# A change to a kernel

A Trainium2 kernel in Tile. Each change is traced through the code before it is run; then its result is given, and at the end why.

## The inputs

From the reference program:

~~~python
D_MODEL = 1024
BATCH = 1
SEQ = 1024
DEPTH = 1
DEC_BATCH = 8
DEC_SEQ = 4
PAST_LEN = 8192
PAGE_SIZE = 128
EPS = 1e-6
A_HEADS = D_MODEL // 256
A_DK = 128
A_DV = 128
A_QK_W = A_HEADS * A_DK
A_V_W = A_HEADS * A_DV
A_CONV = 4
A_CONV_CH = 2 * A_QK_W + A_V_W
A_CHUNK = 64
A_IN = A_CONV_CH + A_V_W + 2 * A_HEADS
B_N = 64
B_HEADS = D_MODEL // 128
B_W = B_HEADS * B_N
B_DECAY_LORA = 64
B_AAA_LORA = 64
B_GATE_LORA = 128
B_LN_EPS = 64e-5
B_IN = 3 * B_W + B_DECAY_LORA + B_AAA_LORA + B_GATE_LORA
C_WIDTH = D_MODEL // 2
C_BLOCKS = 8
C_BLOCK = C_WIDTH // C_BLOCKS
C_CONV = 4
C_POW = 8.0
C_IN = 2 * C_WIDTH
N_BRANCH = 3
BRANCH_W = A_V_W
G_IN = N_BRANCH * D_MODEL
N_IN = A_IN + B_IN + C_IN + G_IN
D_FF = 4 * D_MODEL
kernel_name = 'hybrid_gdn_rwkv7_rglru_decode_step'
_first_inputs = setup_inputs
_narrow_inputs = setup_inputs
~~~

The reference program's inputs, by name, type and shape:

~~~text
x_prompt: float32 [1, 1024, 1024]
x_sample: float32 [8, 4, 1024]
state_a_S: float32 [1, 8, 4, 128, 128]
state_a_conv: float32 [1, 8, 3, 1536]
state_b_S: float32 [1, 8, 8, 64, 64]
state_b_shift: float32 [1, 8, 1, 1792]
state_c_h: float32 [1, 8, 512]
state_c_conv: float32 [1, 8, 3, 512]
norm1_g: float32 [1, 1024]
w_in: float32 [1, 1024, 7944]
a_conv_w: float32 [1, 4, 1536]
a_A_log: float32 [1, 4]
a_dt_bias: float32 [1, 4]
a_norm_g: float32 [1, 128]
b_mu: float32 [1, 1792]
b_w0: float32 [1, 512]
b_w_up: float32 [1, 64, 512]
b_a0: float32 [1, 512]
b_a_up: float32 [1, 64, 512]
b_g_up: float32 [1, 128, 512]
b_k_k: float32 [1, 512]
b_k_a: float32 [1, 512]
b_r_k: float32 [1, 8, 64]
b_ln_w: float32 [1, 512]
b_ln_b: float32 [1, 512]
c_conv_w: float32 [1, 4, 512]
c_conv_b: float32 [1, 512]
c_wa: float32 [1, 8, 64, 64]
c_ba: float32 [1, 512]
c_wx: float32 [1, 8, 64, 64]
c_bx: float32 [1, 512]
c_L: float32 [1, 512]
w_branch: float32 [1, 3, 512, 1024]
w_out: float32 [1, 1024, 1024]
norm2_g: float32 [1, 1024]
w_up: float32 [1, 1024, 4096]
w_down: float32 [1, 4096, 1024]
final_norm_g: float32 [1024]
~~~

## The kernel

This version passes the check below. Parts that the changes do not touch are left out, as marked.

~~~python
from contextlib import ExitStack
import numpy as np
import concourse.bass as bass
import concourse.tile as tile
from concourse import mybir
F32 = mybir.dt.float32
F32R = mybir.dt.float32r
I32 = mybir.dt.int32
AXX = mybir.AxisListType.X
AF = mybir.ActivationFunctionType
ALU = mybir.AluOpType
PSUM = bass.MemoryType.PSUM
D = 1024
T0 = 1024
NB = 8
NS = 4
TS = NB * NS
# ... lines 18 to 21 left out
SEG = 256
EPS = 1e-6
GN_EPS = 64e-5
DECAY_C = float(np.exp(-0.5))
# ... lines 26 to 67 left out
NP_ = _pcols()
# ... lines 69 to 73 left out
def _consts():
# ... lines 75 to 91 left out
    lo = (q[:, None] // 16 % 2 == 1) & (c32[None, :] // 16 == 0)
# ... lines 93 to 130 left out
def pack(i):
# ... lines 132 to 143 left out
    P = np.zeros((128, NP_), np.float32)
# ... lines 145 to 172 left out
    lo = np.zeros((128, 3, 512), np.float32)
# ... lines 174 to 201 left out
def unpack(r):
    y = r["yT"].transpose(2, 1, 0).reshape(NT, D)
    ac = r["o_ac"].transpose(2, 1, 0).reshape(27, 1536)
    bs = r["o_bs"].transpose(2, 1, 0).reshape(9, 1792)
    ch = r["o_ch"].transpose(2, 1, 0).reshape(9, 512)
# ... lines 207 to 216 left out
class K:
# ... lines 218 to 220 left out
        self.V, self.A, self.P, self.T, self.S = (tc.nc.vector, tc.nc.scalar, tc.nc.gpsimd, tc.nc.tensor, tc.nc.sync)
        self.n = 0
        self.lo_eng = tc.nc.vector
    def pool(self, name, bufs=1, side=None, psum=False):
# ... lines 225 to 230 left out
    def tile(self, pool, shape, tag, bufs=None, dt=F32):
        self.n += 1
        kw = {} if bufs is None else {"bufs": bufs}
        return pool.tile(list(shape), dt, name=f"{tag}_{self.n}", tag=tag, **kw)
    def c(self, name, rows=128):
        if name in self.fill:
            return self.fill[name][:rows]
        o, n = CCOL[name]
        return self.con[:rows, o:o + n]
    def p(self, name, k=0):
        o, _ = PCOL[name]
        return self.par[:, o + k:o + k + 1]
    def d(self, name, k=0):
        t = self.der[name]
        return t[:, k:k + 1]
    def weights(self, src):
        his, los = [], []
        for q in range(2):
# ... lines 249 to 251 left out
            lo = self.tile(self.wp, [128, 4, 128], "wlo", self.wb[1], F32R)
# ... lines 253 to 259 left out
    def mm3(self, ps, whi, wlo, xhi, xlo, ks, start, stop):
        T = self.T
# ... lines 262 to 267 left out
    def gemm(self, src, xhi, xlo, evac, order=((0, 0), (1, 0), (0, 1), (1, 1), (2, 0), (2, 1))):
        hi, lo = self.weights(src)
# ... lines 270 to 278 left out
    def gemm_half(self, src, xhi, xlo, evac, groups=range(NG)):
        hi, lo = self.weights(src)
# ... lines 281 to 289 left out
    def padded(self, name, hist, state, tag, bufs, gemm=None):
# ... lines 291 to 309 left out
def build(tc, ap):
    nc = tc.nc
    with ExitStack() as ctx:
        k = K(tc, ctx, ap)
        V, A, P, T, S = k.V, k.A, k.P, k.T, k.S
# ... lines 315 to 318 left out
        k.pr = pr_cm.__enter__()
# ... lines 320 to 325 left out
        k.par = cp.tile([128, NP_], F32, name="par")
# ... lines 327 to 332 left out
        scr = {}
        scr["y"] = tc.dram_tile([3, 4, 128, NT], F32, name="scr_y")
        scr["t"] = tc.dram_tile([3, 8, 128, NT], F32, name="scr_t")
        zwb, zwa = 1 + T0 + NB * 5, 3 + T0 + NB * 7
        scr["l"] = tc.dram_tile([128, 2, NT], F32, name="scr_l")
        scr["zb"] = [tc.dram_tile([128, 3, zwb], F32, name=f"scr_zb{s}") for s in range(4)]
# ... lines 339 to 355 left out
        with k.pool("n1", side="right") as np_:
# ... lines 357 to 375 left out
                        (V if e == "V" else P).tensor_tensor(out=sq, in0=xg[:, j], in1=xg[:, j], op=ALU.mult)
# ... lines 377 to 410 left out
            def start_gemm(g):
                for i, nm in enumerate(START):
                    ps = k.gps()
                    hi, lo = wts[nm]
# ... lines 415 to 428 left out
        def par(name):
            o, n = PCOL[name]
            return k.par[:, o:o + n]
        V.tensor_scalar(out=der("omu", 14), in0=par("bmu"), scalar1=-1.0, scalar2=1.0, op0=ALU.mult, op1=ALU.add)
        V.tensor_scalar(out=der("hw0", 4), in0=par("bw0"), scalar1=0.5, scalar2=None, op0=ALU.mult)
        V.tensor_scalar(out=der("ha0", 4), in0=par("ba0"), scalar1=0.5, scalar2=None, op0=ALU.mult)
        V.tensor_scalar(out=der("hang", 1), in0=par("ang"), scalar1=0.5, scalar2=None, op0=ALU.mult)
        V.tensor_scalar(out=der("oka", 4), in0=par("bka"), scalar1=-1.0, scalar2=1.0, op0=ALU.mult, op1=ALU.add)
        V.tensor_scalar(out=der("hba", 4), in0=par("cba"), scalar1=0.5, scalar2=None, op0=ALU.mult)
        V.tensor_scalar(out=der("hbx", 4), in0=par("cbx"), scalar1=0.5, scalar2=None, op0=ALU.mult)
        t1, t2 = der("t1", 4), der("t2", 4)
        A.activation(out=t1, in_=par("cL"), func=AF.Abs)
        A.activation(out=t1, in_=t1, func=AF.Exp, scale=-1.0)
        A.activation(out=t1, in_=t1, func=AF.Ln, bias=k.c("one"))
        V.tensor_scalar(out=t2, in0=par("cL"), scalar1=-1.0, scalar2=0.0, op0=ALU.mult, op1=ALU.max)
        V.tensor_tensor(out=t1, in0=t1, in1=t2, op=ALU.add)
        V.tensor_scalar(out=der("cs", 4), in0=t1, scalar1=-4.0, scalar2=None, op0=ALU.mult)
        V.tensor_scalar(out=der("ncs", 4), in0=t1, scalar1=4.0, scalar2=None, op0=ALU.mult)
        A.activation(out=der("nea", 1), in_=par("alog"), func=AF.Exp)
        V.tensor_scalar(out=k.der["nea"], in0=k.der["nea"], scalar1=-1.0, scalar2=None, op0=ALU.mult)
        mp_cm = k.pool("bc", side="right")
        mp = mp_cm.__enter__()
        ps_cm = k.pool("pseq", psum=True)
        pq = ps_cm.__enter__()
        def big(n=NT):
            return k.tile(mp, [128, n], "a4", 6)
        def rps(fam="r"):
            return k.tile(k.pr, [128, 512], "r" + fam, 2)
        def k1(shape=(128, SEG), tag="k1", bufs=6):
            return k.tile(mp, shape, tag, bufs)
# ... lines 459 to 473 left out
        SEGS = [(SEG * i, SEG) for i in range(T0 // SEG)] + [(T0, TS)]
        def window(w, seg, hist):
            t0, n = seg
            if t0 == T0:
                sv = w[:, :NB * (hist + NS)].rearrange("p (b w) -> p b w", b=NB)
                return lambda j: sv[:, :, j:j + NS]
            return lambda j: w[:, j:j + n]
# ... lines 481 to 490 left out
        A.activation(out=t, in_=ya, func=AF.Abs)
        A.activation(out=t, in_=t, func=AF.Exp, scale=-1.0)
        A.activation(out=t, in_=t, func=AF.Ln, bias=k.c("one"))
        V.scalar_tensor_tensor(out=t, in0=ya, scalar=0.0, in1=t, op0=ALU.max, op1=ALU.add)
        V.tensor_scalar(out=t, in0=t, scalar1=k.d("nea"), scalar2=None, op0=ALU.mult)
        V.tensor_tensor_scan(out=glt, data0=m128, data1=t, initial=0.0, op0=ALU.mult, op1=ALU.add)
# ... lines 497 to 499 left out
        for b0, nb in ((0, 4), (4, 4), (8, 1)):
# ... lines 501 to 508 left out
        ps = k.tile(k.pr, [128, 4, 128], "rr", 2)
# ... lines 510 to 514 left out
        V.tensor_tensor(out=glm, in0=k.c("gls", 32).rearrange("p (b h) -> p b h", b=8),
                        in1=gla[:32, 8:9].to_broadcast([32, 8, 4]), op=ALU.mult)
# ... lines 517 to 519 left out
        A.activation(out=glb.rearrange("p b h -> p (b h)"), in_=ps[:, 2, 0:32], func=AF.Exp)
        sc = c2.tile([128, 7, 9, 4], F32, name="sc")
        tg = c2.tile([128, 9, 4], F32, name="tg")
        for r, bs in ((128, slice(0, 8)), (32, slice(8, 9))):
# ... lines 524 to 533 left out
        A.activation(out=egl, in_=gla[:, 0:8], func=AF.Exp)
        def shift(wf, ci, seg, dst, tmpt):
            A.activation(out=as_(tmpt, seg), in_=wf(0), func=AF.Copy, scale=k.p("bmu", ci))
            V.scalar_tensor_tensor(out=as_(dst, seg), in0=wf(1), scalar=k.d("omu", ci), in1=as_(tmpt, seg),
                                   op0=ALU.mult, op1=ALU.add)
        def bchunk(name, ci):
            z, sv = zst[name] if name in zst else k.padded(name, 1, st_bs[:, ci], "z", 2)
            P.tensor_copy(o_bs[:, ci, 0:1], z[:, T0:T0 + 1])
            P.tensor_copy(o_bs[:, ci, 1:], sv[:, :, NS])
            return z
        FULL = ((0, T0), (T0, TS))
        def lora_in(name, ci):
            z = bchunk(name, ci)
            dst, t_ = big(), big()
# ... lines 548 to 551 left out
        A.activation(out=lg, in_=lg, func=AF.Tanh, scale=0.5)
        V.tensor_scalar(out=lg, in0=lg, scalar1=0.5, scalar2=0.5, op0=ALU.mult, op1=ALU.add)
        S.dma_start(scr["l"][:, 1], lg)
        lw = lora_in("xwa", 12)
        A.activation(out=lw[0:64], in_=lw[0:64], func=AF.Tanh)
        S.dma_start(scr["l"][:, 0], lw)
        sp_cm.__exit__(None, None, None)
        cw = k.tile(mp, [128, 2, 4, 128], "GM", 1)
        S.dma_start(cw, ap["cw"])
        def c_in(i):
# ... lines 562 to 564 left out
            for seg in FULL:
                wf = window(z[:, wcols(seg, 3)], seg, 3)
# ... lines 567 to 603 left out
        cur = c_in(0)
        for i in range(4):
            nxt = c_in(i + 1) if i < 3 else None
            c_scan(i, *cur)
            cur = nxt
        mp_cm.__exit__(None, None, None)
        mp_cm = k.pool("mid", side="right")
        mp = mp_cm.__enter__()
# ... lines 612 to 635 left out
        Q = [slice(32 * i, 32 * i + 32) for i in range(4)]
        def expand(out, x, mask, nb, q):
            V.tensor_tensor(out=out.rearrange("p b (q c) -> p b q c", q=q), in0=x.unsqueeze(2).to_broadcast([128, nb, q, x.shape[2]]),
                            in1=mask.unsqueeze(1).unsqueeze(3).to_broadcast([128, nb, q, x.shape[2]]), op=ALU.mult)
        def tri32(fam, nb, l_of, transposed, u16):
            tl = lambda nm: k.tile(mp, [128, 4 if fam == "r" else 2, 32], nm + fam, 1)[:, :nb]
            w = lambda a: a.rearrange("p b c -> p (b c)")
            XT, X = tl("ixt"), tl("ix")
            expand(XT, u16, k.c("h2"), nb, 2)
            V.transpose(out=w(X), in_=w(XT))
            ps = rps(fam)
            psv = ps[:, :nb * 32].rearrange("p (b c) -> p b c", b=nb)
            for b in range(nb):
                for i in range(4):
                    T.matmul(psv[Q[i], b], l_of(i, b), (X if transposed else XT)[Q[i], b], start=True, stop=True)
            y = tl("iy")
            V.tensor_tensor(out=y, in0=psv, in1=k.c("lo16" if transposed else "nup16").unsqueeze(1).to_broadcast([128, nb, 32]), op=ALU.mult)
            ps = rps(fam)
            psv = ps[:, :nb * 32].rearrange("p (b c) -> p b c", b=nb)
            for b in range(nb):
                for i in range(4):
                    if transposed:
                        T.matmul(psv[Q[i], b], y[Q[i], b], XT[Q[i], b], start=True, stop=True)
                    else:
                        T.matmul(psv[Q[i], b], X[Q[i], b], y[Q[i], b], start=True, stop=True)
            V.tensor_tensor(out=XT, in0=psv, in1=XT, op=ALU.add)
# ... lines 662 to 720 stand in the diff
                        T.matmul(ps[H[h], b:b + 1], tt[H[h], 64 * b:64 * b + 64], k.c("ones")[H[h], 0:1], start=True, stop=True)
                rk2 = k.tile(mp, [128, 4], "rk2", 2)
# ... lines 723 to 755 stand in the diff
                    psv = ps[:, :nb * 128].rearrange("p (b c) -> p b c", b=nb)
                    for b in range(nb):
                        T.matmul(psv[:, b], BK[H[h], b].rearrange("p j t -> p (j t)"), AR[H[h], b].rearrange("p j t -> p (j t)"),
                                 start=True, stop=True)
                    V.tensor_tensor(out=GM[:, h, 0:nb], in0=psv,
                                    in1=k.c("gms" if samp else "gm").unsqueeze(1).to_broadcast([128, nb, 128]), op=ALU.mult)
                BT = k1([128, 4, 128], "BT", 2)
                ps = rps()
                for b in range(nb):
                    T.transpose(ps[:, 128 * b:128 * b + 128], BK[:, b].rearrange("p j t -> p (j t)"), k.c("ident"))
                A.copy(BT[:, 0:nb], ps[:, :nb * 128].rearrange("p (b c) -> p b c", b=nb))
                M = k.tile(mp, [128, 4, 64], "im", 2)[:, :nb]
                for h in range(2):
                    V.tensor_tensor(out=M[H[h]], in0=GM[H[h], h, 0:nb, 0:64],
# ... lines 770 to 775 stand in the diff
                    expand(W, u16, k.c("d4"), nb, 4)
                else:
                    X, XT, y = tri32("r", nb, lambda i, b: M[Q[i], b, 32 * (i % 2):32 * (i % 2) + 32], True, u16)
                    expand(W, XT, k.c("d2"), nb, 2)
                    ps = rps()
                    psv = ps[:, :nb * 32].rearrange("p (b c) -> p b c", b=nb)
# ... lines 782 to 796 stand in the diff
                    for h in range(2):
                        T.matmul(psv[H[h], b], GM[H[1 - h], h, b, 0:64], UV[H[1 - h], b, h], start=True, stop=True)
                VT = k1([128, 4, 64], "VT", 2)
# ... lines 800 to 868 stand in the diff
                mv = k.tile(mp, [128, 2, 4], "mv", 2)[:, :, :nb]
                V.tensor_reduce(out=mv[:, 0], in_=O, axis=AXX, op=ALU.add)
                V.tensor_scalar(out=mv[:, 0], in0=mv[:, 0], scalar1=1.0 / 64, scalar2=None, op0=ALU.mult)
                V.tensor_tensor(out=O, in0=O, in1=mv[:, 0].unsqueeze(2).to_broadcast([128, nb, 64]), op=ALU.subtract)
                A.square(sq, O)
                V.tensor_reduce(out=mv[:, 1], in_=sq, axis=AXX, op=ALU.add)
                V.tensor_scalar(out=mv[:, 1], in0=mv[:, 1], scalar1=1.0 / 64, scalar2=GN_EPS, op0=ALU.mult, op1=ALU.add)
                rs = rsqrt(mv[:, 1], [128, nb], "r")
                V.tensor_tensor(out=O, in0=O, in1=rs.unsqueeze(2).to_broadcast([128, nb, 64]), op=ALU.mult)
                ps = k.tile(pq, [128, 512], "sr", 1)
                for b in range(nb):
# ... lines 880 to 889 stand in the diff
                if ci is not None:
                    store_tail(o_ac[:, ci], z, sv, 3)
                S.dma_start(scr["za"][h][:, j], z[:, 0:zwa])
            return dict(h=h, St=None)
        def gdn_seg(R, seg):
            h = R["h"]
            if True:
                t0, n0 = seg
                samp = t0 == T0
                nb = 1 if samp else SEG // 128
                n = 32 if samp else 128
                zw = k.tile(mp, [128, 4, SEG + 3], "zwa", 1)
                wc_ = wcols(seg, 3)
                nw = wc_.stop - wc_.start
                S.dma_start(zw[:, :, :nw], scr["za"][h][:, :, wc_])
                gr = k.tile(mp, [128, SEG], "gr", 1)
                S.dma_start(gr[:, :n0], scr["g"][h:h + 1, t0:t0 + n0].to_broadcast([128, n0]))
                kq = k.tile(mp, [128, 2, SEG], "kq", 2)
                vv = k.tile(mp, [128, SEG], "vv", 1)
                zg = k.tile(mp, [128, SEG], "zg", 2)
                for j, ci in enumerate((4 + h, h, 8 + h)):
                    wf = window(zw[:, j, :nw], seg, 3)
                    a3 = as_(kq[:, j] if j < 2 else vv, seg)
                    A.activation(out=a3, in_=wf(0), func=AF.Copy, scale=k.p("acw", ci))
                    for w_ in range(1, 4):
                        V.scalar_tensor_tensor(out=a3, in0=wf(w_), scalar=k.p("acw", 12 * w_ + ci), in1=a3, op0=ALU.mult, op1=ALU.add)
                    if j == 1:
                        E = k.tile(mp, [128, 2, SEG], "E", 1)
                        A.activation(out=E[:, :, :n0], in_=kq[:, :, :n0], func=AF.Tanh, scale=0.5)
                        V.scalar_tensor_tensor(out=kq[:, :, :n0], in0=E[:, :, :n0], scalar=1.0, in1=kq[:, :, :n0],
                                               op0=ALU.add, op1=ALU.mult)
                zf = window(zw[:, 3, :nw], seg, 3)(3)
# ... lines 922 to 927 left out
                kv = k.tile(mp, [128, 2, 2, 128], "kv", 2)
# ... lines 929 to 944 left out
                bs = slice(t0 // 128, t0 // 128 + nb)
# ... lines 946 to 949 left out
                for b in range(nb):
                    blk = t0 // 128 + b
                    lk = slice(128 * b, 128 * b + n)
                    tk = slice(t0 + 128 * b, t0 + 128 * b + n)
# ... lines 954 to 956 left out
                    ar = k.tile(mp, [128, 2, 128], "ar", 2)
# ... lines 958 to 960 left out
                    A.activation(out=ar[:n, 0, :n], in_=ar[:n, 0, :n], func=AF.Exp, bias=sc[:n, 4, blk, h:h + 1])
                    A.activation(out=ar[:n, 1, :n], in_=ar[:n, 1, :n], func=AF.Exp, bias=sc[:n, 5, blk, h:h + 1])
# ... lines 963 to 965 left out
                if samp:
# ... lines 967 to 970 left out
                St = R["St"]
                TT = k.tile(mp, [128, 2, 128], "TT", 2)
                if samp:
                    V.tensor_tensor(out=TT[:32, 0, 0:32].rearrange("p (q c) -> p q c", q=2),
                                    in0=u16[:, 0].unsqueeze(1).to_broadcast([32, 2, 16]),
                                    in1=k.c("d4", 32)[:, 0:2].unsqueeze(2).to_broadcast([32, 2, 16]), op=ALU.mult)
                else:
                    X, XT, y = tri32("g", nb, lambda i, b: LA[Q[i], b, 0, 32 * i:32 * i + 32], False, u16)
                    expand(TT, XT, k.c("q4"), nb, 4)
                    X64 = k.tile(mp, [64, 2, 64], "x64", 1)
                    V.tensor_tensor(out=X64.rearrange("p b (q c) -> p b q c", q=2), in0=X[0:64].unsqueeze(2).to_broadcast([64, nb, 2, 32]),
                                    in1=k.c("d2", 64).unsqueeze(1).unsqueeze(3).to_broadcast([64, nb, 2, 32]), op=ALU.mult)
                    ps = rps("g")
                    psv = ps[:, :nb * 32].rearrange("p (b c) -> p b c", b=nb)
                    for b in range(nb):
                        for a in (0, 2):
                            T.matmul(psv[Q[a], b], LA[Q[a + 1], b, 0, 32 * a:32 * a + 32], XT[Q[a + 1], b], start=True, stop=True)
                    A.mul(y[Q[0]], psv[Q[0]], -1.0)
                    A.mul(y[Q[2]], psv[Q[2]], -1.0)
                    ps = rps("g")
                    psv = ps[:, :nb * 32].rearrange("p (b c) -> p b c", b=nb)
                    for b in range(nb):
# ... lines 993 to 1001 stand in the diff
                    y64 = k.tile(mp, [64, 2, 64], "y64", 1)
                    A.mul(y64, ps[0:64, 0:64 * nb].rearrange("p (b c) -> p b c", b=nb), -1.0)
                    ps = rps("g")
                    for b in range(nb):
                        T.matmul(ps[0:64, 64 * b:64 * b + 64], X64[:, b], y64[:, b], start=True, stop=True)
                    A.copy(TT[0:64, 0:nb, 64:128], ps[0:64, 0:64 * nb].rearrange("p (b c) -> p b c", b=nb))
                oa = k.tile(mp, [128, 2, 128], "oa", 1)
                oss = k.tile(mp, [128, 2], "oss", 2)
                if samp:
                    S0s = k.tile(mp, [128, NB, 128], "S0", 1)
                    S.dma_start(S0s, ap["st_aS"][h])
                for b in range(nb):
                    blk = t0 // 128 + b
                    lk = slice(128 * b, 128 * b + n)
                    if not samp:
                        p1 = k.tile(pq, [128, 512], "sg", 1)
                    first = blk == 0
                    tm = k.tile(mp, [128, 128], "gtm", 1)
                    qs = k.tile(mp, [128, 128], "gqs", 1)
                    if samp:
                        pz = k.tile(pq, [128, 512], "sg", 1)
                        pzv = pz[:, 0:64].rearrange("p (j b t) -> p j b t", j=2, b=NB)
                        for bb in range(NB):
                            T.matmul(pzv[:, :, bb], S0s[:, bb], kq[:, :, 4 * bb:4 * bb + 4], start=True, stop=True)
                        zT = k.tile(mp, [128, 2, 32], "gzT", 1)
                        V.tensor_copy(zT.rearrange("p j t -> p (j t)"), pz[:, 0:64])
                        p1 = k.tile(pq, [128, 512], "sg", 1)
                        for j in range(2):
                            T.transpose(p1[:32, 128 * j:128 * j + 128], zT[:, j], k.c("ident"))
                    elif not first:
                        for j in range(2):
                            T.matmul(p1[:, 128 * j:128 * j + 128], kq[:, j, lk], St, start=True, stop=True)
                    if first:
                        tmv = kv[:, 1, b]
                    else:
                        V.scalar_tensor_tensor(out=tm[:n], in0=p1[:n, 0:128], scalar=sl[:, 1, b:b + 1], in1=kv[:n, 1, b],
                                               op0=ALU.mult, op1=ALU.add)
                        A.activation(out=qs[:n], in_=p1[:n, 128:256], func=AF.Copy, scale=sc[:n, 0, blk, h:h + 1])
                        tmv = tm[:n]
# ... lines 1041 to 1046 stand in the diff
                    else:
                        V.tensor_tensor(out=oa[:n, b], in0=p1[:n, 384:512], in1=qs[:n], op=ALU.add)
                    osq = k.tile(mp, [128, 128], "jk", 1)
                    A.activation(out=osq[:n], in_=oa[:n, b], func=AF.Square, accum_out=oss[:n, b:b + 1])
                    if samp:
                        P.tensor_tensor(out=S0s, in0=S0s, in1=glb[:, :, h:h + 1].to_broadcast([128, NB, 128]), op=ALU.mult)
                        for q in range(2):
                            ux = k.tile(mp, [128, 4, 128], "ux", 1)[:32]
                            P.tensor_tensor(out=ux, in0=u[:32].unsqueeze(1).to_broadcast([32, 4, 128]),
                                            in1=k.c("ubm", 32)[:, 4 * q:4 * q + 4].unsqueeze(2).to_broadcast([32, 4, 128]), op=ALU.mult)
                            p2 = k.tile(pq, [128, 512], "sg", 1)
                            T.matmul(p2, kv[:32, 0, b], ux.rearrange("p b c -> p (b c)"), start=True, stop=True)
                            sf = S0s[:, 4 * q:4 * q + 4].rearrange("p b c -> p (b c)")
                            V.tensor_tensor(out=sf, in0=p2, in1=sf, op=ALU.add)
# ... lines 1061 to 1067 stand in the diff
                        else:
                            V.scalar_tensor_tensor(out=Sn, in0=St, scalar=egl[:, blk, h:h + 1], in1=p2[:, 0:128], op0=ALU.mult, op1=ALU.add)
                        St = Sn
                        if blk == 7:
                            S.dma_start(ap["o_aS"][h], St)
                R["St"] = St
                yield
                V.tensor_scalar(out=oss[:n, :nb], in0=oss[:n, :nb], scalar1=1.0 / 128, scalar2=None, op0=ALU.mult)
                V.scalar_tensor_tensor(out=oss[:n, :nb], in0=ss[:, 1], scalar=128.0 * EPS, in1=oss[:n, :nb], op0=ALU.mult, op1=ALU.add)
                rs = rsqrt(oss[:n, :nb], [n, nb], "o")
                ps = k.tile(pq, [128, 512], "sg", 1)
                for b in range(nb):
                    A.activation(out=oa[:n, b], in_=oa[:n, b], func=AF.Copy, scale=rs[:, b:b + 1])
                    T.transpose(ps[:, 128 * b:128 * b + n], oa[:n, b], k.c("ident", n)[:, :n])
# ... lines 1082 to 1097 stand in the diff
        mp_cm.__exit__(None, None, None)
        mg_cm = k.pool("mrg", side="left")
        mg = mg_cm.__enter__()
        yp_cm = k.pool("yp", side="left")
        yp = yp_cm.__enter__()
        def load_y(n):
            hi, lo = [], []
            for j in range(4):
                yr = k.tile(yp, [128, NT], "yr", 1)
                S.dma_start(yr, scr["y"][n, j])
# ... lines 1108 to 1111 left out
                A.copy(a, yr)
                V.tensor_tensor(out=b, in0=yr, in1=a.bitcast(F32), op=ALU.subtract)
                hi.append(a)
                lo.append(b)
            return hi, lo
        yc = load_y(2)
        def gate(n, c):
            tz = k.tile(k.zp, [128, NT], "z", 2)
            def evg(g, ps):
                A.activation(out=tz[:, gl(g)], in_=ps, func=AF.Tanh, scale=0.5)
            k.gemm_in(f"g{n}_{c}", evg)
            S.dma_start(scr["t"][n, c], tz)
# ... lines 1124 to 1259 left out
~~~

## The check

Each version is built for the chip and then run in the instruction-level simulator with its race detector on. The run must end, and the outputs must be finite and agree with the reference within bounds. A version can fail by a data race, a semaphore race, a deadlock, NaN or inf, wrong values, a read of memory that it has not written, or a refusal by the build. The simulator fills memory that was never written with NaN and refuses most reads of bytes that still belong to an earlier tile. Tile gives a tile its slot at its first write; tiles of one tag take their slots in the order in which the code first writes them, while other ready work may be reordered; a deadlock over slots is found when the kernel is built.

## Change 1, to the kernel above

~~~diff
--- before.py
+++ after.py
@@ -662,59 +662,79 @@
             V.transpose(out=w(X), in_=w(XT))
             return X, XT, tl("iz")
         H = [slice(0, 64), slice(64, 128)]
-        def rwkv_gemm(s):
-            for j, (nm, ci) in enumerate((("br", s), ("bk", 4 + s), ("bv", 8 + s))):
-                z = bchunk(f"{nm}{s}", ci)
-                S.dma_start(scr["zb"][s][:, j], z[:, 0:zwb])
-            lo = k.tile(mp, [128, 3, 128], "lora", 1)
-            S.dma_start(lo, ap["lora"][s])
-            return dict(s=s, lora=lo, N=None)
+        def rwkv_gemm(s2):
+            lo = k.tile(mp, [128, 2, 3, 128], "lora", 1)
+            for i in range(2):
+                s = 2 * s2 + i
+                for j, (nm, ci) in enumerate((("br", s), ("bk", 4 + s), ("bv", 8 + s))):
+                    z = bchunk(f"{nm}{s}", ci)
+                    S.dma_start(scr["zb"][s][:, j], z[:, 0:zwb])
+                S.dma_start(lo[:, i], ap["lora"][s])
+            return dict(s2=s2, lora=lo, N=None)
         def rwkv_seg(R, seg):
-            s, lora = R["s"], R["lora"]
+            s2, lora = R["s2"], R["lora"]
             if True:
                 t0, n = seg
                 samp = t0 == T0
-                nb, tl = (1, 32) if samp else (SEG // 64, 64)
+                nb, tl, w = (2, 32, 64) if samp else (4, 64, 128)
                 tk = slice(t0, t0 + n)
-                f = lambda a: a[:, :n]
-                ch = lambda a: a[:, :n].rearrange("p (c t) -> p c t", t=tl)
-                zw = k.tile(mp, [128, 3, SEG + 1], "zwb", 1)
+                pr = lambda a, i: a[:, w * i:w * i + n]
+                ch = lambda a: a[:, :nb * 64].rearrange("p (c t) -> p c t", t=64)[:, :, 0:tl]
+                ii = lambda a: a[:, :2 * w].rearrange("p (i t) -> p i t", i=2)[:, :, 0:n]
+                pad = lambda a: P.memset(a[:, :nb * 64].rearrange("p (c t) -> p c t", t=64)[:, :, 32:64], 0.0)
+                pc = lambda nm: par(nm)[:, 2 * s2:2 * s2 + 2].unsqueeze(2).to_broadcast([128, 2, n])
+                zw = k.tile(mp, [128, 2, 3, SEG // 2 + 1], "zwb", 1)
                 wc_ = wcols(seg, 1)
                 nw = wc_.stop - wc_.start
-                S.dma_start(zw[:, :, :nw], scr["zb"][s][:, :, wc_])
-                wf = [window(zw[:, j, :nw], seg, 1) for j in range(3)]
-                ll = k.tile(mp, [128, 2, SEG], "ll", 1)
+                for i in range(2):
+                    S.dma_start(zw[:, i, :, :nw], scr["zb"][2 * s2 + i][:, :, wc_])
+                ll = k.tile(mp, [128, 2, SEG // 2], "ll", 1)
                 S.dma_start(ll[:, :, :n], scr["l"][:, :, tk])
+                def shifted(j, dst, tmp):
+                    for i in range(2):
+                        shift(window(zw[:, i, j, :nw], seg, 1), 4 * j + 2 * s2 + i, seg, pr(dst, i), pr(tmp, i))
                 AR = k1([128, 4, 2, 64], "AR", 2)
                 BK = k1([128, 4, 2, 64], "BK", 1)
                 if samp:
                     for a in (AR, BK):
-                        P.memset(a[:, 0, :, 32:64], 0.0)
+                        P.memset(a[:, 0:nb, :, 32:64], 0.0)
                 ar = lambda j: AR[:, 0:nb, j, 0:tl]
                 ps = rps()
-                T.matmul(ps[:, 0:n], lora[:, 0], ll[:, 0, :n], start=True, stop=True)
-                T.matmul(ps[:, 256:256 + n], lora[:, 1], ll[:, 0, :n], start=True, stop=True)
                 WA = k1([128, 2, SEG], "WA", 1)
-                A.activation(out=WA[:, 0, :n], in_=ps[:, 0:n], func=AF.Tanh, scale=0.5, bias=k.d("hw0", s))
-                A.activation(out=WA[:, 1, :n], in_=ps[:, 256:256 + n], func=AF.Tanh, scale=0.5, bias=k.d("ha0", s))
-                A.activation(out=WA[:, :, :n], in_=WA[:, :, :n], func=AF.Copy, scale=0.5, bias=0.5)
+                for j, bias in ((0, "hw0"), (1, "ha0")):
+                    for i in range(2):
+                        T.matmul(pr(ps[:, 256 * j:256 * j + 256], i), lora[:, i, j], ll[:, 0, :n], start=True, stop=True)
+                    for i in range(2):
+                        A.activation(out=pr(WA[:, j], i), in_=pr(ps[:, 256 * j:256 * j + 256], i), func=AF.Tanh, scale=0.5,
+                                     bias=k.d(bias, 2 * s2 + i))
                 lgd, av = WA[:, 0], WA[:, 1]
+                if samp:
+                    for a in (lgd, av):
+                        A.activation(out=ch(a), in_=ch(a), func=AF.Copy, scale=0.5, bias=0.5)
+                else:
+                    A.activation(out=WA, in_=WA, func=AF.Copy, scale=0.5, bias=0.5)
                 G = k1()
-                V.tensor_tensor_scan(out=f(G), data0=k.c("m4" if samp else "m64"), data1=f(lgd), initial=0.0,
-                                     op0=ALU.mult, op1=ALU.add)
-                V.tensor_tensor(out=f(lgd), in0=f(G), in1=f(lgd), op=ALU.subtract)
-                A.activation(out=f(lgd), in_=f(lgd), func=AF.Exp, scale=-DECAY_C)
+                if samp:
+                    for i in range(2):
+                        V.tensor_tensor_scan(out=pr(G, i), data0=k.c("m4"), data1=pr(lgd, i), initial=0.0, op0=ALU.mult, op1=ALU.add)
+                else:
+                    V.tensor_tensor_scan(out=G, data0=k.c("m64"), data1=lgd, initial=0.0, op0=ALU.mult, op1=ALU.add)
+                V.tensor_tensor(out=ch(lgd), in0=ch(G), in1=ch(lgd), op=ALU.subtract)
+                A.activation(out=ch(lgd), in_=ch(lgd), func=AF.Exp, scale=-DECAY_C)
                 ei, eg = k1(), G
-                A.activation(out=f(ei), in_=f(G), func=AF.Exp, scale=DECAY_C)
-                A.activation(out=f(eg), in_=f(G), func=AF.Exp, scale=-DECAY_C)
-                wc = k.tile(mp, [128, 8], "wc", 2)
-                P.tensor_copy(wc[:, 0:NB if samp else nb], eg[:, 3:32:4] if samp else eg[:, 63::64])
+                A.activation(out=ch(ei), in_=ch(G), func=AF.Exp, scale=DECAY_C)
+                A.activation(out=ch(eg), in_=ch(G), func=AF.Exp, scale=-DECAY_C)
+                wc = k.tile(mp, [128, 16], "wc", 2)
+                if samp:
+                    P.tensor_copy(wc.rearrange("p (i b) -> p i b", i=2), ch(eg)[:, :, 3:32:4])
+                else:
+                    P.tensor_copy(wc[:, 0:nb], eg[:, 63::64])
                 zk, kk, tt = k1(), k1(), k1()
-                shift(wf[1], 4 + s, seg, zk, tt)
-                A.activation(out=f(kk), in_=f(zk), func=AF.Copy, scale=k.p("bkk", s))
+                shifted(1, zk, tt)
+                V.tensor_tensor(out=ii(kk), in0=ii(zk), in1=pc("bkk"), op=ALU.mult)
                 if samp:
-                    P.memset(tt[:, 32:64], 0.0)
-                A.square(f(tt), f(kk))
+                    pad(tt)
+                A.square(ch(tt), ch(kk))
                 ps = rps()
                 for b in range(nb):
                     for h in range(2):
@@ -723,33 +743,24 @@
                 V.tensor_scalar(out=rk2[:, :nb], in0=ps[:, 0:nb], scalar1=EPS, scalar2=None, op0=ALU.add)
                 V.reciprocal(out=rk2[:, :nb], in_=rk2[:, :nb])
                 V.scalar_tensor_tensor(out=ar(0), in0=ch(kk), scalar=-1.0, in1=ch(lgd), op0=ALU.mult, op1=ALU.mult)
-                V.tensor_tensor(out=f(kk), in0=f(kk), in1=f(av), op=ALU.mult)
-                A.activation(out=f(av), in_=f(av), func=AF.Identity, scale=k.p("bka", s), bias=k.d("oka", s))
-                V.tensor_tensor(out=f(zk), in0=f(zk), in1=f(av), op=ALU.mult)
+                V.tensor_tensor(out=ch(kk), in0=ch(kk), in1=ch(av), op=ALU.mult)
+                for i in range(2):
+                    A.activation(out=pr(av, i), in_=pr(av, i), func=AF.Identity, scale=k.p("bka", 2 * s2 + i), bias=k.d("oka", 2 * s2 + i))
+                V.tensor_tensor(out=ch(zk), in0=ch(zk), in1=ch(av), op=ALU.mult)
                 for src, j in ((kk, 0), (zk, 1)):
                     for h in range(2):
                         V.tensor_tensor(out=BK[H[h], 0:nb, j if h == 0 else 1 - j, 0:tl], in0=ch(src)[H[h]], in1=ch(ei)[H[h]], op=ALU.mult)
-                zr, zv = k1(), k1(tag="zv", bufs=2)
-                shift(wf[0], s, seg, zr, tt)
+                zr, zv = k1(tag="zr", bufs=2), k1(tag="zv", bufs=2)
+                shifted(0, zr, tt)
                 V.tensor_tensor(out=ar(1), in0=ch(zr), in1=ch(eg), op=ALU.mult)
-                V.scalar_tensor_tensor(out=f(zr), in0=f(zr), scalar=k.p("brk", s), in1=f(zk), op0=ALU.mult, op1=ALU.mult)
-                shift(wf[2], 8 + s, seg, zv, tt)
-                UV = k1([128, 4, 2, 64], "UV", 2)
-                if samp:
-                    P.memset(zv[:, 32:64], 0.0)
+                V.tensor_tensor(out=ii(zr), in0=ii(zr), in1=pc("brk"), op=ALU.mult)
+                V.tensor_tensor(out=ch(zr), in0=ch(zr), in1=ch(zk), op=ALU.mult)
+                shifted(2, zv, tt)
                 ps = rps()
-                for b in range(nb):
-                    for h in range(2):
-                        T.matmul(ps[H[1 - h], 64 * b:64 * b + 64], zv[H[h], 64 * b:64 * b + 64], k.c("eye64")[H[h]], start=True, stop=True)
-                pv4 = ps[:, :nb * 64].rearrange("p (b c) -> p b c", b=nb)
-                A.copy(UV[64:128, 0:nb, 0], pv4[64:128])
-                A.copy(UV[0:64, 0:nb, 1], pv4[0:64])
-                ps = rps()
-                T.matmul(ps[:, 0:n], k.c("bones"), f(zr), start=True, stop=True)
-                T.matmul(ps[:, 256:256 + n], lora[:, 2], ll[:, 1, :n], start=True, stop=True)
-                V.tensor_tensor(out=f(zv), in0=ps[:, 0:n], in1=f(zv), op=ALU.mult)
+                for i in range(2):
+                    T.matmul(pr(ps[:, 256:512], i), lora[:, i, 2], ll[:, 1, :n], start=True, stop=True)
                 og = k1(tag="og", bufs=2)
-                A.copy(f(og), ps[:, 256:256 + n])
+                A.copy(ch(og), ch(ps[:, 256:512]))
                 GM = k.tile(mp, [128, 2, 4, 128], "GM", 2)
                 for h in range(2):
                     ps = rps()
@@ -770,6 +781,23 @@
                                     in1=rk2[H[h], :nb].unsqueeze(2).to_broadcast([64, nb, 64]), op=ALU.mult)
                 u16 = inv16("r", M.rearrange("p b (q c) -> p b q c", q=4), k.c("d4"), nb, 128, False)
                 yield
+                UV = k1([128, 4, 2, 64], "UV", 1)
+                if samp:
+                    pad(zv)
+                ps = rps()
+                for b in range(nb):
+                    for h in range(2):
+                        T.matmul(ps[H[1 - h], 64 * b:64 * b + 64], zv[H[h], 64 * b:64 * b + 64], k.c("eye64")[H[h]], start=True, stop=True)
+                pv4 = ps[:, :nb * 64].rearrange("p (b c) -> p b c", b=nb)
+                A.copy(UV[64:128, 0:nb, 0], pv4[64:128])
+                A.copy(UV[0:64, 0:nb, 1], pv4[0:64])
+                ps = rps()
+                if samp:
+                    for i in range(2):
+                        T.matmul(pr(ps, i), k.c("bones"), pr(zr, i), start=True, stop=True)
+                else:
+                    T.matmul(ps[:, 0:256], k.c("bones"), zr, start=True, stop=True)
+                V.tensor_tensor(out=ch(zv), in0=ch(ps), in1=ch(zv), op=ALU.mult)
                 W = k.tile(mp, [128, 4, 64], "invr", 2)[:, :nb]
                 N = R["N"]
                 if samp:
@@ -782,15 +810,15 @@
                     for b in range(nb):
                         for a in (0, 2):
                             T.matmul(psv[Q[a + 1], b], M[Q[a], b, 32:64], X[Q[a], b], start=True, stop=True)
-                    A.copy(y[Q[1]], psv[Q[1]])
-                    A.copy(y[Q[3]], psv[Q[3]])
+                    V.tensor_copy(y[Q[1]], psv[Q[1]])
+                    V.tensor_copy(y[Q[3]], psv[Q[3]])
                     ps = rps()
                     psv = ps[:, :nb * 32].rearrange("p (b c) -> p b c", b=nb)
                     for b in range(nb):
                         for a in (0, 2):
                             T.matmul(psv[Q[a], b], y[Q[a + 1], b], XT[Q[a + 1], b], start=True, stop=True)
-                    A.copy(W[Q[0], :, 32:64], psv[Q[0]])
-                    A.copy(W[Q[2], :, 32:64], psv[Q[2]])
+                    V.tensor_copy(W[Q[0], :, 32:64], psv[Q[0]])
+                    V.tensor_copy(W[Q[2], :, 32:64], psv[Q[2]])
                 ps = rps()
                 psv = ps[:, :nb * 64].rearrange("p (b c) -> p b c", b=nb)
                 for b in range(nb):
@@ -800,69 +828,75 @@
                 A.copy(VT[:, 0:nb], psv)
                 O = k1([128, 4, 64], "k3", 2)[:, :nb]
                 if samp:
-                    N0s = k.tile(mp, [128, NB, 64], "S0", 1)
-                    S.dma_start(N0s, ap["st_bS"][s])
-                    zT = k.tile(mp, [128, 2, 64], "zT", 1)
+                    N0s = k.tile(mp, [128, 2, NB, 64], "S0", 1)
+                    zT = k.tile(mp, [128, 2, 2, 64], "zT", 1)
                     P.memset(zT, 0.0)
                     pz = k.tile(pq, [128, 512], "sr", 1)
-                    pzv = pz[:, 0:64].rearrange("p (j b t) -> p j b t", j=2, b=NB)
-                    for bb in range(NB):
-                        for h in range(2):
-                            T.matmul(pzv[H[h], :, bb], N0s[H[h], bb], AR[H[h], 0, :, 4 * bb:4 * bb + 4], start=True, stop=True)
-                    V.tensor_copy(zT[:, :, 0:32], pz[:, 0:64].rearrange("p (j t) -> p j t", j=2))
-                for b in range(nb):
+                    for i in range(2):
+                        S.dma_start(N0s[:, i], ap["st_bS"][2 * s2 + i])
+                        pzv = pz[:, 64 * i:64 * i + 64].rearrange("p (j b t) -> p j b t", j=2, b=NB)
+                        for bb in range(NB):
+                            for h in range(2):
+                                T.matmul(pzv[H[h], :, bb], N0s[H[h], i, bb], AR[H[h], i, :, 4 * bb:4 * bb + 4], start=True, stop=True)
+                    V.tensor_copy(zT[:, :, :, 0:32], pz[:, 0:128].rearrange("p (i j t) -> p i j t", i=2, j=2))
+                first = N is None and not samp
+                for b in range(nb // 2):
+                    c = lambda i: (nb // 2) * i + b
+                    bs = slice(b, nb, nb // 2)
                     p1 = k.tile(pq, [128, 512], "sr", 1)
-                    first = N is None and not samp
+                    v1 = lambda q: p1[:, 128 * q:128 * q + 128].rearrange("p (i c) -> p i c", i=2)
+                    ih = [(i, H[h], h) for i in range(2) for h in range(2)]
                     if first:
-                        tm = VT[:, b]
+                        tm = VT[:, bs]
                     else:
-                        tm = k.tile(mp, [128, 64], "tm", 2)
-                        for h in range(2):
-                            r = H[h]
+                        tm = k.tile(mp, [128, 2, 64], "tm", 2)
+                        for i, r, h in ih:
                             if samp:
-                                T.matmul(p1[r, 0:64], zT[r, 0], k.c("eye64")[r], start=True, stop=True)
+                                T.matmul(v1(0)[r, i], zT[r, i, 0], k.c("eye64")[r], start=True, stop=True)
                             else:
-                                T.matmul(p1[r, 0:64], AR[r, b, 0], N[r], start=True, stop=True)
-                        V.tensor_tensor(out=tm, in0=p1[:, 0:64], in1=VT[:, b], op=ALU.add)
-                    for h in range(2):
-                        T.matmul(p1[H[h], 64:128], W[H[h], b], tm[H[h]], start=True, stop=True)
-                    V.tensor_scalar(out=UV[0:64, b, 0], in0=p1[0:64, 64:128], scalar1=rk2[0:64, b:b + 1], scalar2=None, op0=ALU.mult)
-                    A.activation(out=UV[64:128, b, 1], in_=p1[64:128, 64:128], func=AF.Copy, scale=rk2[64:128, b:b + 1])
-                    for h in range(2):
-                        r = H[h]
+                                T.matmul(v1(0)[r, i], AR[r, c(i), 0], N[r, i], start=True, stop=True)
+                        V.tensor_tensor(out=tm, in0=v1(0), in1=VT[:, bs], op=ALU.add)
+                    for i, r, h in ih:
+                        T.matmul(v1(1)[r, i], W[r, c(i)], tm[r, i], start=True, stop=True)
+                    V.tensor_tensor(out=UV[0:64, bs, 0], in0=v1(1)[0:64], in1=rk2[0:64, bs].unsqueeze(2).to_broadcast([64, 2, 64]), op=ALU.mult)
+                    V.tensor_tensor(out=UV[64:128, bs, 1], in0=v1(1)[64:128], in1=rk2[64:128, bs].unsqueeze(2).to_broadcast([64, 2, 64]), op=ALU.mult)
+                    if not samp:
+                        for i, r, h in ih:
+                            T.matmul(v1(2)[r, i], BT[:, c(i), 64 * h:64 * h + 64], UV[:, c(i), h], start=True, stop=True)
+                    for i, r, h in ih:
                         if samp:
-                            T.matmul(p1[r, 192:256], zT[r, 1], k.c("eye64")[r], start=True, stop=False)
+                            T.matmul(v1(3)[r, i], zT[r, i, 1], k.c("eye64")[r], start=True, stop=False)
                         elif not first:
-                            T.matmul(p1[r, 192:256], AR[r, b, 1], N[r], start=True, stop=False)
-                        T.matmul(p1[r, 192:256], GM[:, h, b, 64:128], UV[:, b, h], start=first, stop=True)
-                    A.copy(O[:, b], p1[:, 192:256])
+                            T.matmul(v1(3)[r, i], AR[r, c(i), 1], N[r, i], start=True, stop=False)
+                        T.matmul(v1(3)[r, i], GM[:, h, c(i), 64:128], UV[:, c(i), h], start=first, stop=True)
+                    A.copy(O[:, bs], v1(3))
                     if samp:
-                        p2 = k.tile(pq, [128, 512], "sr", 1)
-                        for q in range(2):
-                            ux = k.tile(mp, [128, 2, 4, 64], "ux", 1)
-                            for h in range(2):
-                                P.tensor_tensor(out=ux[:, h], in0=UV[:, b, h].unsqueeze(1).to_broadcast([128, 4, 64]),
-                                                in1=k.c("uvm")[:, 4 * q:4 * q + 4].unsqueeze(2).to_broadcast([128, 4, 64]), op=ALU.mult)
-                            for h in range(2):
-                                T.matmul(p2[H[h], 256 * q:256 * q + 256], BT[:, b, 64 * h:64 * h + 64],
-                                         ux[:, h].rearrange("p b c -> p (b c)"), start=True, stop=True)
-                        nf = N0s.rearrange("p b c -> p (b c)")
-                        V.tensor_tensor(out=nf, in0=p2, in1=nf, op=ALU.add)
-                        P.tensor_tensor(out=N0s, in0=N0s, in1=wc[:, 0:NB].unsqueeze(2).to_broadcast([128, NB, 64]), op=ALU.mult)
-                        S.dma_start(ap["o_bSs"][s], N0s)
+                        for i in range(2):
+                            p2 = k.tile(pq, [128, 512], "sr", 1)
+                            for q in range(2):
+                                ux = k.tile(mp, [128, 2, 4, 64], "ux", 1)
+                                for h in range(2):
+                                    P.tensor_tensor(out=ux[:, h], in0=UV[:, i, h].unsqueeze(1).to_broadcast([128, 4, 64]),
+                                                    in1=k.c("uvm")[:, 4 * q:4 * q + 4].unsqueeze(2).to_broadcast([128, 4, 64]), op=ALU.mult)
+                                for h in range(2):
+                                    T.matmul(p2[H[h], 256 * q:256 * q + 256], BT[:, i, 64 * h:64 * h + 64],
+                                             ux[:, h].rearrange("p b c -> p (b c)"), start=True, stop=True)
+                            nf = N0s[:, i].rearrange("p b c -> p (b c)")
+                            V.tensor_tensor(out=nf, in0=p2, in1=nf, op=ALU.add)
+                            P.tensor_tensor(out=N0s[:, i], in0=N0s[:, i], in1=wc[:, 8 * i:8 * i + 8].unsqueeze(2).to_broadcast([128, NB, 64]), op=ALU.mult)
+                            S.dma_start(ap["o_bSs"][2 * s2 + i], N0s[:, i])
                     else:
-                        for h in range(2):
-                            T.matmul(p1[H[h], 128:192], BT[:, b, 64 * h:64 * h + 64], UV[:, b, h], start=True, stop=True)
-                        Nn = k.tile(mp, [128, 64], "N", 2)
+                        Nn = k.tile(mp, [128, 2, 64], "N", 2)
+                        wcb = wc[:, bs].unsqueeze(2).to_broadcast([128, 2, 64])
                         if first:
-                            V.tensor_scalar(out=Nn, in0=p1[:, 128:192], scalar1=wc[:, b:b + 1], scalar2=None, op0=ALU.mult)
+                            V.tensor_tensor(out=Nn, in0=v1(2), in1=wcb, op=ALU.mult)
                         else:
-                            Nw = k.tile(mp, [128, 64], "Nw", 2)
-                            A.activation(out=Nw, in_=N, func=AF.Copy, scale=wc[:, b:b + 1])
-                            V.scalar_tensor_tensor(out=Nn, in0=p1[:, 128:192], scalar=wc[:, b:b + 1], in1=Nw, op0=ALU.mult, op1=ALU.add)
-                        N = Nn
+                            V.tensor_tensor(out=Nn, in0=v1(2), in1=N, op=ALU.add)
+                            V.tensor_tensor(out=Nn, in0=Nn, in1=wcb, op=ALU.mult)
+                        N, first = Nn, False
                         if t0 + 64 * b == T0 - 64:
-                            S.dma_start(ap["o_bS"][s], N)
+                            for i in range(2):
+                                S.dma_start(ap["o_bS"][2 * s2 + i], N[:, i])
                 R["N"] = N
                 yield
                 sq = k1([128, 4, 64], "k3", 2)[:, :nb]
@@ -880,10 +914,12 @@
                     for h in range(2):
                         T.matmul(ps[H[h], 64 * b:64 * b + 64], O[H[h], b], k.c("eye64")[H[h]], start=True, stop=True)
                 O = k1(tag="k3", bufs=2)
-                A.activation(out=f(O), in_=ps[:, 0:n], func=AF.Identity, scale=k.p("lnw", s), bias=k.p("lnb", s))
-                P.tensor_tensor(out=f(O), in0=f(O), in1=f(zv), op=ALU.add)
-                P.tensor_tensor(out=f(O), in0=f(O), in1=f(og), op=ALU.mult)
-                S.dma_start(scr["y"][1, s][:, tk], f(O))
+                for i in range(2):
+                    A.activation(out=pr(O, i), in_=pr(ps, i), func=AF.Identity, scale=k.p("lnw", 2 * s2 + i), bias=k.p("lnb", 2 * s2 + i))
+                P.tensor_tensor(out=ch(O), in0=ch(O), in1=ch(zv), op=ALU.add)
+                P.tensor_tensor(out=ch(O), in0=ch(O), in1=ch(og), op=ALU.mult)
+                for i in range(2):
+                    S.dma_start(scr["y"][1, 2 * s2 + i][:, tk], pr(O, i))
         def gdn_gemm(h):
             for j, (nm, ci) in enumerate((("ak", 4 + h), ("aq", h), ("av", 8 + h), ("az", None))):
                 z, sv = k.padded(f"{nm}{h}", 3, None if ci is None else st_ac[:, ci], "z", 2)
@@ -993,9 +1029,9 @@
                         for a in (0, 2):
                             T.matmul(psv[Q[a], b], X[Q[a], b], y[Q[a], b], start=True, stop=True)
                         T.matmul(psv[Q[1], b], y[Q[0], b], X[Q[0], b], start=True, stop=True)
-                    A.copy(TT[Q[2], 0:nb, 96:128], psv[Q[2]])
-                    A.copy(X64[Q[1], :, 0:32], psv[Q[1]])
-                    A.copy(TT[Q[0], 0:nb, 32:64], psv[Q[0]])
+                    V.tensor_copy(TT[Q[2], 0:nb, 96:128], psv[Q[2]])
+                    V.tensor_copy(X64[Q[1], :, 0:32], psv[Q[1]])
+                    V.tensor_copy(TT[Q[0], 0:nb, 32:64], psv[Q[0]])
                     ps = rps("g")
                     for b in range(nb):
                         T.matmul(ps[0:64, 64 * b:64 * b + 64], LA[64:128, b, 0, 0:64], TT[64:128, b, 64:128], start=True, stop=True)
@@ -1041,6 +1077,8 @@
                     T.matmul(p1[:n, 256:384], TT[:n, b, :n], tmv, start=True, stop=True)
                     u = k.tile(mp, [128, 128], "gu", 2)
                     A.copy(u[:n], p1[:n, 256:384])
+                    if not samp:
+                        T.matmul(p1[:, 0:128], kv[:, 0, b], u, start=True, stop=True)
                     T.matmul(p1[:n, 384:512], LA[:n, b, 1, :n], u[:n], start=True, stop=True)
                     if first:
                         V.tensor_copy(oa[:n, b], p1[:n, 384:512])
@@ -1061,7 +1099,6 @@
                         S.dma_start(ap["o_aSs"][h], S0s)
                     else:
                         p2 = p1
-                        T.matmul(p2[:, 0:128], kv[:, 0, b], u, start=True, stop=True)
                         Sn = k.tile(mp, [128, 128], "St", 2)
                         if first:
                             V.tensor_copy(Sn, p2[:, 0:128])
@@ -1082,16 +1119,22 @@
                 V.scalar_tensor_tensor(out=zg[:, :n0], in0=ps[:, :n0], scalar=k.d("hang"), in1=zg[:, :n0], op0=ALU.mult, op1=ALU.mult)
                 S.dma_start(scr["y"][0, h][:, t0:t0 + n0], zg[:, :n0])
         table("exp_and_others")
+        SEGB = [(SEG // 2 * i, SEG // 2) for i in range(2 * T0 // SEG)] + [(T0, TS)]
         cur = [iter((0, 0)), iter((0, 0))]
-        for s in range(4):
-            Rb, Ra = rwkv_gemm(s), gdn_gemm(s)
-            for seg in SEGS:
-                nxt = [rwkv_seg(Rb, seg), gdn_seg(Ra, seg)]
-                for u, v in zip(cur[::-1], nxt[::-1]):
-                    next(v)
-                    next(u)
-                    next(u, None)
-                cur = nxt
+        def step(q, unit):
+            next(unit, None)
+            next(cur[q], None)
+            next(cur[q], None)
+            cur[q] = unit
+        ra = rb = None
+        for i in range(20):
+            if i % 5 == 0:
+                ra = gdn_gemm(i // 5)
+            if i in (0, 10):
+                rb = rwkv_gemm(i // 10)
+            step(0, gdn_seg(ra, SEGS[i % 5]))
+            if i % 10 < 9:
+                step(1, rwkv_seg(rb, SEGB[i % 10]))
         for u in cur:
             next(u)
             next(u, None)
~~~

### Trace

1. The hunks, in order.
- `rwkv_gemm(s2)`: handles chunks s = 2*s2 and 2*s2+1. Tile "lora" becomes [128,2,3,128], 1 buf.
- `rwkv_seg` head: segments of 128 tokens × 2 channel blocks. Touches "zwb", "ll", "AR", "BK", "WA", G, "wc" [128,16], and the helpers `pr`, `ch`, `ii`, `pad`, `pc`.
- Middle: "zr" gets its own tag (2 bufs). `UV` (now 1 buf), the `eye64` transposes and the `bones` product move after the first yield.
- Inverse: four copies go from ScalarE to VectorE.
- Recurrence: two blocks per trip in one "sr" bank. "N", "tm", "zT" and "S0" get an i axis, and "Nw" goes.
- Output: ends per block i.
- gdn: three copies go to VectorE, and the `p1[:, 0:128]` matmul moves up.
- Driver: `SEGB`, `step`, 20 trips.

2. Does the driver visit every unit in order? `SEGB` has 2*1024/256 = 8 segments of 128 plus the tail, so 9. Trip 0 makes gdn head 0 and pair 0, starts a unit on each side, and takes two values from each dummy `iter((0, 0))`. Trip 4 starts gdn's tail, and trip 5 makes head 1. Trip 8 starts pair 0's tail, and trip 9 has `i % 10 < 9` false, so that tail stays in `cur[1]`. Trip 10 makes pair 1, runs stage 1 of its segment 0, then the tail's stages 2 and 3. Trip 18 starts pair 1's tail, and trip 19 handles gdn only. The final loop finishes both. All 20 gdn and 18 rwkv units run, each as stage 1 of the new, then stages 2 and 3 of the old. State is in order too: `R["N"]` is set in the old unit's stage 2 before the next unit reads it, and each pair or head has its own dict.

3. Can `rwkv_gemm(1)` in trip 10 overwrite a "lora" still needed, or wait on it for ever? The pending tail's last use is `lora[:, i, 2]`, which stands before its first yield, in trip 8. The slot is therefore free. `ll[:, 1, :n]` is also read only there.

4. Which tiles cross a yield, and with how many slots? Across the first yield: AR 2, BT 2, M ("im") 2, GM 2, rk2 2, wc 2, zv 2, og 2, and zr, now `k1(tag="zr", bufs=2)`. At most two units are alive while the new one is in stage 1, so two slots are enough. zr left tag "k1" for a tag of its own, and `bones` now reads it in stage 2. UV's first write and last read both lie in stage 2, so one slot is enough. BK, WA, zw and ll are read only in stage 1. In the printed lines tag "k1" holds G, ei, zk, kk, tt: five against six. No slot cycle appears in the printed lines.

5. Do the column layouts agree? Normal: w = 128, nb = 4, block i at 128*i, chunks of 64, so chunk (i,b) is 2*i+b. `c(i) = 2*i + b` and `bs = slice(b, 4, 2)` give {0,2} for b=0 and {1,3} for b=1. Tail: w = 64, nb = 2, n = 32, so `pr` gives 0:32 and 64:96. `ch` gives the same columns, as does `ii`, and `bs` is {0,1} with `c(i) = i`. The scan with `m64` over 256 columns restarts at 128 because the block boundary is a multiple of 64. The tail scans each block with the 32-column `m4`.

6. Is any unwritten byte read in the tail? `BK` and `AR` have 32:64 of chunks 0 and 1 cleared by `P.memset(a[:, 0:nb, :, 32:64], 0.0)`. The ones-matmuls read `tt` 0:64 and 64:128: `pad(tt)` fills 32:64 and 96:128, and `A.square(ch(tt), ch(kk))` fills the rest. zv is read full width by the `eye64` matmuls, and `pad(zv)` comes first in stage 2. The `bones` output is written at 0:32 and 64:96 and read through `ch(ps)`. The gate output is written at 256:288 and 320:352 and read through `ch(ps[:, 256:512])`. The 16 columns of `wc` come from `ch(eg)[:, :, 3:32:4]`, two by eight. zT is cleared whole before its live columns are copied.

7. Window and DMA: segment 0 needs 129 columns (nw with history 1) and zw has SEG//2+1 = 129. The tail needs NB*5 = 40. `wcols` and `as_` are left out. Their arguments keep the form (t0, n) with a slice n wide.

8. Recurrence arithmetic. The old state was p*wc + N*wc, the new `(v1(2) + N) * wcb`, with wcb from the same chunks `bs`. For the first chunk it is `v1(2)*wcb`. The last state is stored where t0 + 64*b = 960: segment t0 = 896, b = 1, both blocks. In the tail, pz at 64*i holds (j,b,t) = 2*8*4, and the copy reads (i,j,t) with t = 32, the same order. Decay for block i is `wc[:, 8*i:8*i+8]`.

9. Are PSUM accumulation groups interleaved? For each (i,h), `v1(3)[r,i]` gets its start matmul and its accumulating one back to back; no other start falls between them. `v1(2)` is complete before `v1(3)`. Clearing bits for later groups keeps data, as the Trainium skill's PSUM page says. The H[0] and H[1] writes go to different quadrants. The recurrence's 64-row tiles keep row and column half equal, so two different row tiles do not write one quadrant. The bank is shared between PE writes and VectorE/ScalarE reads, but Tile orders same-bank pairs.

10. The moved gdn matmul overwrites `p1[:, 0:128]`. Its only previous reader is the `tm` instruction, and tm feeds the 256:384 matmul and then u, on which the moved matmul depends. The `qs` read of 128:256 is elsewhere in the bank, and Tile tracks it. `Sn` reads 0:128 later, and nothing writes there between. Non-tail n is 128, so u is fully written.

11. Operand rules. `Nn` has one PSUM input, as do `tm` and both UV products. All PSUM data is fp32. GpSimd's `pad`, ux and O operations touch SBUF only. Two-input SBUF VectorE operations such as `ii(zk)` with `pc("bkk")` start at partition 0, and the BK products use the same H[h] on both inputs. The VectorE copies keep output and input on the same quadrant. The largest "sr" use is one 2 KiB bank. zT, N0s and `pz` slices have matching shapes.

12. Tail slots of one-buffer tags: pz is released by the zT copy before p1's first write. p1's last read is `A.copy(O[:, bs], v1(3))`, before p2's first write. "S0" is [128,2,8,64] = 4096 B, equal to gdn's [128,8,128], and each user finishes with it inside its own stage 2.

13. Space: lora +1536, zr +2048, UV -2048, ll -1024, zT +512, tm +512, N +512, Nw -512, wc +64: about +1.6 KiB per partition. The total cannot be formed from the printed lines, so a small refusal risk stays. gdn_gemm(0) now precedes rwkv_gemm(0). If `zst` held an rwkv chunk, slot order for "z" might matter, but the lines that fill `zst` are left out.

14. Weighing: no fault follows from the printed lines. The riskiest new access is the deferred read of zr and zv in stage 2 while the next unit's stage 1 writes its own; `zr, zv = k1(tag="zr", bufs=2), k1(tag="zv", bufs=2)` closes it. What remains is space and unseen helpers. The forecast is a pass.

Verdict before the run: it passes the check (chance of passing: 83 in 100).

### Result

The version passed the check.

## Why change 1 passed

A near version deadlocked:

~~~text
DeadlockException: Deadlock detected!
Tile zT_2542_14554 (needed by I-14555, InstMemset from kernel.py::832) is waiting for a slot of tag 'zT' of pool 'mid' (bufs=1); all of that tag's slots are held by zT_1535_9293.
Tile lora_1394_8353 (needed by I-8648, InstDMACopy from kernel.py::672) is waiting for a slot of tag 'lora' of pool 'mid' (bufs=1); all of that tag's slots are held by lora_276_2063.
Tile zwb_1606_9648 (needed by I-9649, InstDMACopy from kernel.py::690) is waiting for a slot of tag 'zwb' of pool 'mid' (bufs=1); all of that tag's slots are held by zwb_1498_9130.
[cut]
~~~

From that version to this one:

~~~diff
--- before.py
+++ after.py
@@ -689,5 +689,5 @@
                 for i in range(2):
                     S.dma_start(zw[:, i, :, :nw], scr["zb"][2 * s2 + i][:, :, wc_])
-                ll = k.tile(mp, [128, 2, SEG // 2], "ll", 2)
+                ll = k.tile(mp, [128, 2, SEG // 2], "ll", 1)
                 S.dma_start(ll[:, :, :n], scr["l"][:, :, tk])
                 def shifted(j, dst, tmp):
@@ -757,4 +757,9 @@
                 V.tensor_tensor(out=ch(zr), in0=ch(zr), in1=ch(zk), op=ALU.mult)
                 shifted(2, zv, tt)
+                ps = rps()
+                for i in range(2):
+                    T.matmul(pr(ps[:, 256:512], i), lora[:, i, 2], ll[:, 1, :n], start=True, stop=True)
+                og = k1(tag="og", bufs=2)
+                A.copy(ch(og), ch(ps[:, 256:512]))
                 GM = k.tile(mp, [128, 2, 4, 128], "GM", 2)
                 for h in range(2):
@@ -793,9 +798,5 @@
                 else:
                     T.matmul(ps[:, 0:256], k.c("bones"), zr, start=True, stop=True)
-                for i in range(2):
-                    T.matmul(pr(ps[:, 256:512], i), lora[:, i, 2], ll[:, 1, :n], start=True, stop=True)
                 V.tensor_tensor(out=ch(zv), in0=ch(ps), in1=ch(zv), op=ALU.mult)
-                og = k1(tag="og", bufs=2)
-                A.copy(ch(og), ch(ps[:, 256:512]))
                 W = k.tile(mp, [128, 4, 64], "invr", 2)[:, :nb]
                 N = R["N"]
~~~

The easiest place to break was trip 10. `rwkv_gemm(1)` writes a new "lora" tile (one slot) while pair 0's tail is still in `cur[1]`, its stages 2 and 3 not yet emitted. It holds because the last reader of the old tile, `T.matmul(pr(ps[:, 256:512], i), lora[:, i, 2], ll[:, 1, :n], start=True, stop=True)`, stands before the first yield, so it was emitted in trip 8.

The near version had that matmul after the yield. The tail's stage 2 then still needed the old tile, while the new unit's stage 1, earlier in the code, needed the new one. The message shows it: `lora_1394_8353` waits for the slot held by `lora_276_2063`.

The edge that closes the cycle is not printed. Likely it is a shared tag such as "rr": the tail's stage 2 tiles are first written after the new unit's stage 1 tiles, which wait for the new "lora". `zwb_1498`, numbered between `lora_1394` and `zT_1535`, is then likely pair 1's stuck first segment, and the zT and zwb waits are consequences.

The deciding rule comes from the task's statement of Tile: tiles of one tag are first written in code order. The build found the deadlock, so no program reached a chip.

The trace in hindsight. The forecast was right. Step 3 decided it: it places the last "lora" read in trip 8, before the tile of trip 10, which is exactly what the near version lacked. Step 14 ranked the two-slot "zr" and "zv" read as riskiest; the near run points to "lora" instead. Step 13's listed terms sum to 1600 B. The pass settles, for the build and simulator, its open doubts about space and about "z" order. Step 4 does not list `u16`, which also crosses the yield; `inv16` is left out. Step 7 rested on the unseen `wcols` and `as_`, and step 12 on gdn's unseen first yield.

To carry over. When staged units are interleaved so that a new group's setup is emitted before the old group's last stages, check for each one-slot tile of the group that its last read stands in a stage already emitted, or that the tag has a slot for both.
